# A change to a kernel

A Trainium2 kernel in raw Bass. Each change is traced through the code before it is run; then its result is given, and at the end why.

## The inputs

From the reference program:

~~~python
D_MODEL = 1024
BATCH = 1
SEQ = 256
DEPTH = 1
C_CONV = D_MODEL
K_CONV = 31
HEAD_DIM = 64
N_HEADS = D_MODEL // HEAD_DIM
N_KV_HEADS = N_HEADS // 8
GROUP = N_HEADS // N_KV_HEADS
WINDOW = 128
Q_BLOCK = 128
N_EXPERTS = 32
TOP_K = 4
D_FF = D_MODEL
SWIGLU_LIMIT = 7.0
SWIGLU_ALPHA = 1.702
MOE_BLOCK = 128
EPS = 1e-5
N_GLU = 2 * C_CONV
N_Q = N_HEADS * HEAD_DIM
N_KV = N_KV_HEADS * HEAD_DIM
N_GATE = 2 * D_MODEL
N_IN = N_GLU + N_Q + 2 * N_KV + N_GATE
kernel_name = "hybrid_conformer_swa_sink_alibi_moe"
_drawn_inputs = setup_inputs
def setup_inputs(seed: int = 0) -> dict:
    key = jax.random.key(seed)
    ks = jax.random.split(key, 26)
    f = jnp.float32
    nrm = lambda k, shape, s: jax.random.normal(k, shape, f) * s
    D, F, E = D_MODEL, D_FF, N_EXPERTS
    return {
        "x": nrm(ks[0], (BATCH, SEQ, D), 1.0),
        "g_mix": 1.0 + nrm(ks[1], (D,), 0.05),
        "w_in": nrm(ks[2], (D, N_IN), D ** -0.5),
        "b_in": nrm(ks[3], (N_IN,), 0.02),
        "conv_w": nrm(ks[4], (K_CONV, C_CONV), K_CONV ** -0.5),
        "conv_b": nrm(ks[5], (C_CONV,), 0.02),
        "conv_ln_g": 1.0 + nrm(ks[6], (C_CONV,), 0.05),
        "conv_ln_b": nrm(ks[7], (C_CONV,), 0.02),
        "w_conv_out": nrm(ks[8], (C_CONV, D), C_CONV ** -0.5),
        "b_conv_out": nrm(ks[9], (D,), 0.02),
        "attn_sinks": nrm(ks[10], (N_HEADS,), 0.5),
        "w_attn_out": nrm(ks[11], (N_Q, D), N_Q ** -0.5),
        "b_attn_out": nrm(ks[12], (D,), 0.02),
        "w_out": nrm(ks[13], (D, D), D ** -0.5),
        "g_ffn": 1.0 + nrm(ks[14], (D,), 0.05),
        "w_router": nrm(ks[15], (D, E), D ** -0.5),
        "b_router": nrm(ks[16], (E,), 0.01),
        "w_gate": nrm(ks[17], (E, D, F), D ** -0.5),
        "b_gate": nrm(ks[18], (E, F), 0.02),
        "w_up": nrm(ks[19], (E, D, F), D ** -0.5),
        "b_up": nrm(ks[20], (E, F), 0.02),
        "w_down": nrm(ks[21], (E, F, D), F ** -0.5),
        "b_down": nrm(ks[22], (E, D), 0.02),
        "g_final": 1.0 + nrm(ks[23], (D,), 0.05),
    }
def setup_inputs(seed=0):
    import zlib
    import numpy as np
    out = dict(_drawn_inputs(seed))
    spreads = {}
    factors = {'conv_ln_b': 3.074, 'b_gate': 6.501, 'b_up': 8.0, 'b_down': 6.139}
    for name, (base, spread) in spreads.items():
        noise = np.random.default_rng([zlib.crc32(name.encode()), seed]).standard_normal(out[name].shape)
        drawn = base * np.exp(spread * noise) if base else spread * noise
        out[name] = __import__('jax').numpy.asarray(drawn.astype(out[name].dtype))
    for name, factor in factors.items():
        out[name] = (out[name] * factor).astype(out[name].dtype)
    return out
~~~

## The kernel

This version passes the check below. Parts that the changes do not touch are left out, as marked.

~~~python
import concourse.bass as bass
from concourse import mybir
from contextlib import ExitStack
P = 128
D = 1024
T = 256
TT = T // P
C = D // P
KTAPS = 31
HD = 64
NH = 16
NE = 32
TOPK = 4
CAP = 64
EPS = 1e-5
PARTS = 3
LIMIT = 7.0
# ... lines 18 to 26 left out
NBLK = NE + EXTRA
# ... lines 28 to 34 left out
IN_COLS = GLU_COLS + [N_GLU + COLS * i for i in range((N_Q + N_KV + 2 * D) // COLS)]
NZ = len(IN_COLS)
N_GLUP = len(GLU_COLS)
N_QP = N_Q // COLS
KV_PIECE = N_GLUP + N_QP
GATE0 = KV_PIECE + 1
NO = D // COLS
NW = D // (P * KPP)
CONV0 = NZ
# ... lines 44 to 46 left out
EROWS = 4
EPIECE = EROWS * D
EW = D // (P * EROWS)
MROWS = EW * EROWS
MATRIX = EW * EPIECE
MPE = 3 * EW
# ... lines 53 to 57 left out
LEAD = MPE - 2 * EW
# ... lines 59 to 90 left out
def build(nc, t_in, out):
# ... lines 92 to 96 left out
    with ctx:
        def sb(name, shape, dt=f32):
            return ctx.enter_context(nc.sbuf_tensor(name, shape, dt))
        def sem(name):
            return ctx.enter_context(nc.semaphore(name))
# ... lines 102 to 123 left out
        hT = part(HT0, C, T)
# ... lines 125 to 142 left out
        cwrows = rows_d[0:KTAPS, :]
# ... lines 144 to 146 left out
        ones_h = sb("ones_bf16", [P, P], bf16)
        scales = sb("x_scales", [P, TT, P])
        before = scales[:, 0, 0:P // 2].bitcast(bf16)
# ... lines 150 to 153 left out
        xT, actT = sb("x_columns", [P, 4, 2, CAP])[:], sb("act_columns", [P, 4, 2, CAP])[:]
        yb, xg = sb("y_block", [P, 512])[:], sb("x_block", [P, 512])[:]
        gmin, hidden = sb("gate_clipped", [P, 512])[:], sb("hidden", [P, 512])[:]
        sel, selw = sb("select", [P, TT, CAP])[:], sb("select_weighted", [P, TT, 2 * CAP])[:]
# ... lines 158 to 175 left out
        ehot = sb("expert_onehot", [PARTS * NE, NBLK + 1])
        epart = sb("expert_of_partition", [PARTS * NE, 1])
        bsel = sb("bias_selector", [PARTS * NE, CAP], bf16)
# ... lines 179 to 181 left out
        def over(t, off, *dims):
            flat = t[:]
            if len(t.shape) == 3:
                flat = flat.rearrange("p a b -> p (a b)")
            if len(t.shape) == 4:
                flat = flat.rearrange("p a b c -> p (a b c)")
# ... lines 188 to 190 left out
            ap = flat[:, off:off + n]
# ... lines 192 to 196 left out
        wrt = over(gmin, 0, C, NE)
        ident4, brt, vecs = over(yb, T, NE), over(yb, T + NE, NE), over(yb, T + 2 * NE, VROWS)
        cen = cv
# ... lines 200 to 203 left out
        logit_parts = over(actT, 0, TT, P)
        logits, marked, le = over(hidden, 0, TT, LW), over(hidden, 80, TT, LW), over(hidden, 160, TT, NE)
        first_half = xg.rearrange("p (c s) -> p c s", c=C)
        cnt = over(gmin, 256, NE)
        flag = sb("flags", [P, PASSES - 1, NE])
        wT = yb[PARTS * NE:P, 0:T]
        sig = xg
        uclip = hidden
        bdown = rows_d[PARTS * NE:P, :]
        bgate, bup = bias_h[:, 0:D], bias_h[:, D:2 * D]
        bias_rest = over(xh, 0, 2 * D)[0:PARTS * NE, :]
# ... lines 215 to 220 left out
        pos, blockno, eids, zero96, enum = (part(FURTHER0 + 96, 96), part(FURTHER0 + 192, EXTRA),
                                            part(FURTHER0 + 208, EXTRA), part(FURTHER0 + 224, 96),
                                            part(FURTHER0 + 320, NE))
# ... lines 224 to 229 stand in the diff
        LOGIT_PARTS = [bank[4][:, T + t * P:T + (t + 1) * P] for t in range(TT)]
        RANKS = [bank[3][:, 0:NE], bank[4][:, NE:2 * NE]]
        COUNTS = bank[4][:, 2 * NE:3 * NE]
        FIRST_COLUMNS = [[bank[6][:, c * CAP:(c + 1) * CAP] for c in range(C)],
                         [bank[(5, 7)[c // 4]][:, c % 4 * CAP:(c % 4 + 1) * CAP] for c in range(C)]]
# ... lines 235 to 239 left out
        bgu_loaded, bdown_loaded, gfin_loaded, out_stored = sem("bgu_loaded"), sem("bdown_loaded"), sem("gfin_loaded"), sem("out_stored")
# ... lines 241 to 245 left out
        piece_done = sem("piece_done")
        squares_new, ss_sum, stds_new, rstd_new = sem("squares_new"), sem("ss_sum"), sem("stds_new"), sem("rstd_new")
        consts, gmix_loaded, cw_loaded, s_upper = sem("consts"), sem("gmix_loaded"), sem("cw_loaded"), sem("s_upper")
        bq_ready = sem("bq_ready")
        parts_done, parts_out, ident4_ready = sem("parts_done"), sem("parts_out"), sem("ident4_ready")
        bias_cut, bias_left = sem("bias_cut"), sem("bias_left")
# ... lines 252 to 264 left out
        s_masked, p_ready = sem("s_masked"), sem("p_ready")
        ln_cen, ln_z, silu_ready, sums_ready = sem("ln_cen"), sem("ln_z"), sem("silu_ready"), sem("sums_ready")
# ... lines 267 to 272 stand in the diff
                                                                sem("weights_ready"), sem("wT_out"))
        le_exp, rstd_ready, cnt_out = sem("le_exp"), sem("rstd_ready"), sem("cnt_out")
        n_ready, ov_ready, ov_step = sem("n_ready"), sem("ov_ready"), sem("ov_step")
        sel_ready, gathered, xg_out, xT_done, xT_ready = sem("sel_ready"), sem("gathered"), sem("xg_out"), sem("xT_done"), sem("xT_ready")
        selw_ready, swT_done, swT_out = sem("selw_ready"), sem("swT_done"), sem("swT_out")
        gmin_ready, sig_ready, act_steps, act_ready = sem("gmin_ready"), sem("sig_ready"), sem("act_steps"), sem("act_ready")
        actT_done, actT_out, yb_out = sem("actT_done"), sem("actT_out"), sem("yb_out")
# ... lines 280 to 286 left out
        def in_rows(flat):
            return flat.rearrange("q (p k) -> q p k", k=MROWS)
        def by_eights(flat):
            return flat.rearrange("q (k p) -> q p k", k=MROWS)
        def arrived(eng, n, later=0):
            eng.wait_ge(slot_full[n % SLOTS], 16 * (n // SLOTS + 1) + 16 * later)
        def matrix_rows(n):
            pair = n % PAIRS if n < NM else FURTHER_PAIRS[n - NM]
            return pairs[pair].rearrange("p (k n) -> p k n", k=MROWS)
        block = ctx.enter_context(nc.Block())
        @block.sync
        def _(sp):
            for t in range(TT):
                sp.dma_start(x[:, t, :], t_in["x"][0, t * P:(t + 1) * P, :]).then_inc(x_loaded[t], 16)
            sp.dma_start(vrows[0:C, :], t_in["g_mix"].rearrange("(c p) -> c p", p=P)).then_inc(gmix_loaded, 16)
            def fetch(n, dst, src):
                if n >= SLOTS:
                    sp.wait_ge(piece_done, n - SLOTS + 1)
                sp.dma_start(dst, src).then_inc(slot_full[n % SLOTS], 16)
            w_in = t_in["w_in"].rearrange("(c p) n -> p c n", p=P)
            for n, col in enumerate(IN_COLS):
                fetch(n, by_cols(n), w_in[:, :, col:col + COLS])
            for first, name in ((CONV0, "w_conv_out"), (ATTN0, "w_attn_out")):
                w = t_in[name].rearrange("(c p) n -> p c n", p=P)
                for i in range(NO):
                    fetch(first + i, by_cols(first + i), w[:, :, COLS * i:COLS * (i + 1)])
            w = t_in["w_out"].rearrange("(i k p) n -> i p k n", p=P, k=KPP)
            for i in range(NW):
                fetch(WOUT0 + i, by_rows(WOUT0 + i), w[i])
            def load(n, lo, hi, full, e, j):
                rows = t_in[("w_gate", "w_up", "w_down")[j]].rearrange("e (p k) n -> e p k n", k=MROWS)
                if isinstance(e, int):
                    src = rows[e, :, lo:hi, :].rearrange("p k n -> p (k n)")
                else:
                    src = rows[bass.ds(e, 1), :, lo:hi, :].rearrange("a p k n -> p (a k n)")
# ... lines 322 to 325 left out
            def refill(n, lo, hi):
# ... lines 327 to 329 left out
                else:
                    sp.wait_ge(piece_done, FRONT + EW * was + (hi + EROWS - 1) // EROWS)
                load(n, lo, hi, rows_full[n % PAIRS, lo], *matrix_source(n))
            sp.wait_ge(piece_done, NZ)
            first_rows(0, 0, silu_ready, 2)
            first_rows(0, 4, s_masked, 4)
            first_rows(4, 4, piece_done, CONV0 + 2)
            first_rows(1, 0, piece_done, CONV0 + 4)
            first_rows(5, 4, piece_done, CONV0 + 4)
# ... lines 339 to 355 left out
            with sp.Fori(LOOP0, (WHOLES[-1] + 1) // PAIRS) as cycle:
                for i in range(PAIRS):
                    b, j = divmod(i + 1, 3)
                    sp.wait_ge(piece_done, cycle * (PAIRS * EW) + (FRONT + EW * (i - PAIRS) + EW))
# ... lines 360 to 363 left out
            sp.wait_ge(piece_done, FRONT + EW * (NM - 3))
            sp.dma_start(gfin, t_in["g_final"].partition_broadcast(P)).then_inc(gfin_loaded, 16)
            sp.wait_ge(n_ready, 1)
            n_blocks = sp.value_load(nblk_i[0:1, 0:1], min_val=NE, max_val=NBLK)
            with sp.If(NE < n_blocks):
                sp.wait_ge(ov_ready, 1)
                sp.wait_ge(piece_done, FRONT + NE * MPE)
                with sp.Fori(NE, NBLK) as b:
                    with sp.If(b < n_blocks):
                        e = sp.value_load(eid_i[0:1, bass.ds(b - NE, 1)], min_val=0, max_val=NE - 1)
                        for j in range(3):
                            for half in range(EW):
                                sp.wait_ge(piece_done, b * MPE + (FRONT + EW * j + half - MPE + 1))
# ... lines 377 to 387 left out
        def _(pool):
# ... lines 389 to 400 left out
            step(pool.memset(ones_h[:], 1.0))
# ... lines 402 to 410 left out
            step(pool.iota(iota[:], pattern=[[0, 2], [1, CAP]], base=1, channel_multiplier=0,
# ... lines 412 to 417 left out
            step(pool.memset(ehot[:], 0.0))
            for rows in (slice(0, NE), slice(NE, 2 * NE), slice(2 * NE, 3 * NE)):
                step(pool.affine_select(out=ehot[rows, 0:NE], in_=ehot[rows, 0:NE], compare_op=ALU.not_equal, fill=1.0,
                                        base=0, pattern=[[-1, NE]], channel_multiplier=1))
            pool.dma_start(sinks, t_in["attn_sinks"].partition_broadcast(P)).then_inc(small_loaded, 16)
            pool.dma_start(brt[:], t_in["b_router"].partition_broadcast(P)).then_inc(small_loaded, 16)
            pool.dma_start(geights[:], t_in["g_ffn"].rearrange("(p k) -> p k", k=MROWS)).then_inc(geights_loaded, 16)
            pool.wait_ge(u_zero, 1)
            for i in range(N_GLUP // 2):
                pool.wait_ge(z_out, 2 * i + 2)
                pool.tensor_tensor(u[:, 2 * i:2 * i + 2, KTAPS - 1:], u[:, 2 * i:2 * i + 2, KTAPS - 1:],
                                   sigb[:, i % 2], ALU.mult).then_inc(u_ready, 1)
            pool.wait_ge(cwT, 1)
            for i, name in enumerate(("b_gate", "b_up")):
                for k in range(PARTS):
                    pool.dma_start(bias_rest[k * NE:(k + 1) * NE, i * D:(i + 1) * D], t_in[name]).then_inc(bgu_loaded, 16)
            pool.dma_start(bdown, t_in["b_down"]).then_inc(bdown_loaded, 16)
        @block.scalar
        def _(act):
            act.preload_act_table(ACT.Sqrt)
            act.wait_ge(consts, 3)
            for t in range(TT):
                act.wait_ge(x_loaded[t], 16)
                act.activation(xh[:, t, :], x[:, t, :], ACT.Square, accum_out=ss[:, 0, t:t + 1]).then_inc(squares, 1)
                act.wait_ge(squares, t + 1)
                act.activation(std[:, 0, t:t + 1], ss[:, 0, t:t + 1], ACT.Sqrt, scale=1.0 / D, bias=eps[:, 0:1]).then_inc(stds, 1)
# ... lines 444 to 453 stand in the diff
                act.wait_ge(piece_done, n + 1)
                for j in range(2):
                    last = act.activation(dst[j], bank[n % 3][:, j * T:(j + 1) * T], func,
                                          bias=vec("b_in", IN_COLS[n] // P + j))
                return last.then_inc(z_out, 1)
            for i in range(N_GLUP // 2):
# ... lines 460 to 462 left out
                act.wait_ge(piece_done, 2 * i + 2)
                for j in range(2):
                    last = act.activation(sigb[:, i % 2, j, :], bank[(2 * i + 1) % 3][:, j * T:(j + 1) * T], ACT.Sigmoid,
                                          bias=vec("b_in", IN_COLS[2 * i + 1] // P + j))
                last.then_inc(z_out, 1)
            act.wait_ge(bq_ready, 1)
            for i in range(N_QP):
                act.wait_ge(piece_done, N_GLUP + i + 1)
                for j in range(2):
                    c = 2 * i + j
                    last = act.activation(qT[:, c, :], bank[(N_GLUP + i) % 3][:, j * T:(j + 1) * T], ACT.Identity,
                                          scale=qscale[:, c:c + 1], bias=bq[:, c:c + 1])
                last.then_inc(z_out, 1)
            act.wait_ge(piece_done, KV_PIECE + 1)
            for g in range(2):
                rows = slice(g * HD, (g + 1) * HD)
                act.activation(kpad[rows, g, :], bank[KV_PIECE % 3][rows, 0:T], ACT.Identity,
                               bias=vec("b_in", IN_COLS[KV_PIECE] // P, rows))
            act.activation(vT[:], bank[KV_PIECE % 3][:, T:2 * T], ACT.Identity,
                           bias=vec("b_in", IN_COLS[KV_PIECE] // P + 1)).then_inc(z_out, 1)
# ... lines 483 to 485 left out
            def gate_piece(i):
                evacuate(GATE0 + i, [gates[:, 2 * i + j, :] for j in range(2)])
# ... lines 488 to 499 left out
            def exponentials(q):
                act.wait_ge(s_masked, q + 1)
                for j in range(4):
                    for n, (lo, hi) in enumerate(((0, P), (P, 3 * P))):
                        act.activation(sc[:, q % 2, j, lo:hi], sc[:, q % 2, j, lo:hi], ACT.Exp, scale=SCALE,
                                       bias=sneg[:, q % 2, n, j:j + 1], accum_out=ssum[:, q % 2, n, j:j + 1])
# ... lines 506 to 512 left out
            act.activation(sq, cen[:], ACT.Square).then_inc(ln_sq, 1)
# ... lines 514 to 517 left out
            act.activation(ln_stds, bank[3][:, 0:T], ACT.Sqrt, scale=1.0 / D, bias=eps[:, 0:1]).then_inc(ln_std, 1)
# ... lines 519 to 522 left out
            for c in range(C):
                if c % 4 == 0:
                    act.wait_ge(ln_z, c // 4 + 1)
                act.activation(sq[:, c, :], cen[:, c, :], ACT.Sigmoid, scale=vec("conv_ln_g", c),
                               bias=vec("conv_ln_b", c)).then_inc(ln_sig, 1)
# ... lines 528 to 538 left out
            act.wait_ge(bgu_loaded, 32 * PARTS)
            act.activation(bias_h, bias_rest, ACT.Copy).then_inc(bias_cut, 1)
            for k in range(1, PARTS):
# ... lines 542 to 545 left out
                last.then_inc(bias_cut, 1)
            act.preload_act_table(ACT.Sqrt)
            act.wait_ge(bias_cut, PARTS)
# ... lines 549 to 555 left out
            def new_std(t):
                act.wait_ge(ss_sum, t + 1)
                act.activation(std[:, 1, t:t + 1], ss[:, 1, t:t + 1], ACT.Sqrt, scale=1.0 / D,
                               bias=eps[:, 0:1]).then_inc(stds_new, 1)
# ... lines 560 to 578 left out
            def copy_y(done):
                act.wait_ge(piece_done, done)
                act.activation(yb, DN[:], ACT.Copy).then_inc(yb_out, 1)
            def moe_block(b, then_gather=True, y_before=True, y_after=False):
                act.wait_ge(gmin_ready, b + 1)
                act.activation(sig, gmin, ACT.Sigmoid, scale=ALPHA).then_inc(sig_ready, 1)
                if not then_gather:
                    act.preload_act_table(ACT.Sqrt)
                if then_gather:
                    act.wait_ge(act_steps, 2 * b + 1)
                    copy_xg(b + 1)
                if y_before:
                    copy_y(b * MPE + (FRONT - LEAD + MPE) if then_gather else FRONT + EW * (NM - 2))
                act.wait_ge(actT_done, b + 1)
                act.activation(actT, A[:].rearrange("p (k h s) -> p k h s", k=4, h=2), ACT.Copy).then_inc(actT_out, 1)
                act.wait_ge(swT_done, b + 2)
                act.activation(swT, B[:, 0:T].rearrange("p (t s) -> p t s", t=TT), ACT.Copy).then_inc(swT_out, 1)
                if y_after:
                    copy_y(b * MPE + (FRONT + MPE))
# ... lines 598 to 611 left out
            def square(t, h):
# ... lines 613 to 615 left out
                act.activation((gmin, hidden)[h], Y[t][h][:], ACT.Square, accum_out=ss[:, 2 + h, t:t + 1]).then_inc(squares, 1)
            def y_std(t):
                act.wait_ge(squares_dve, t + 1)
                act.wait_ge(squares, TT + 2 * t + 2)
                act.activation(std[:, 0, t:t + 1], ss[:, 3, t:t + 1], ACT.Sqrt, scale=1.0 / D,
                               bias=ss[:, 1, t:t + 1]).then_inc(stds, 1)
# ... lines 622 to 631 left out
        def _(dv):
# ... lines 633 to 638 left out
            for t in range(TT):
                dv.wait_ge(stds, t + 1)
                step(dv.reciprocal(rstd[:, 0, t:t + 1], std[:, 0, t:t + 1]))
                dv.tensor_scalar(diag[:, t, :], ident[:], rstd[:, 0, t:t + 1], None, ALU.mult).then_inc(diag_ready, 1)
# ... lines 643 to 648 left out
            for c in range(C):
                if c % (C // 2) == 0:
                    dv.wait_ge(xTp, 2 + c // (C // 2))
                dv.scalar_tensor_tensor(hT[:, c, :], bank[3 + c // 2][:, c % 2 * T:(c % 2 + 1) * T],
                                        vecs[:, g0 + c:g0 + c + 1], rstd_row, ALU.mult, ALU.mult).then_inc(hT_ready, 1)
# ... lines 654 to 668 left out
            dv.tensor_tensor(bq, vecs[:, q0:q0 + NH // 2], qscale, ALU.mult).then_inc(bq_ready, 1)
            dv.wait_ge(cw_out, 1)
            dv.wait_ge(vecs_out, 2)
            with dv.Fori(0, C // 2) as i:
                dv.wait_ge(u_ready, i + 1)
                for k in range(KTAPS):
                    for j in range(2):
                        src = u[:, bass.ds(2 * i + j, 1), k:k + T].rearrange("p a t -> p (a t)")
                        dst = cv[:, bass.ds(2 * i + j, 1), :].rearrange("p a t -> p (a t)")
# ... lines 678 to 711 left out
            def out_piece(k, i):
                n = (CONV0, ATTN0)[k] + i
                dv.wait_ge(piece_done, n + 1)
# ... lines 715 to 764 left out
            dv.tensor_scalar(ln_means, bank[3][:, 0:T], 1.0 / D, None, ALU.mult).then_inc(mean_out, 1)
            dv.wait_ge(mean_out, 1)
            dv.tensor_tensor(cen[:], cv[:], ln_means.unsqueeze(1).to_broadcast([P, C, T]), ALU.subtract).then_inc(ln_cen, 1)
# ... lines 768 to 774 left out
            halves = (slice(0, C // 2), slice(C // 2, C))
            for half in halves:
                dv.tensor_tensor(cen[:, half, :], cen[:, half, :], ln_rstds.unsqueeze(1).to_broadcast([P, C // 2, T]),
                                 ALU.mult).then_inc(ln_z, 1)
            dv.wait_ge(ln_z, 2)
            for c in range(C):
                dv.wait_ge(ln_sig, c + 1)
                last = dv.tensor_scalar(cen[:, c, :], cen[:, c, :], vec("conv_ln_g", c), vec("conv_ln_b", c), ALU.mult, ALU.add)
            step(last)
            for half in halves:
                dv.tensor_tensor(cen[:, half, :], cen[:, half, :], sq[:, half, :], ALU.mult).then_inc(silu_ready, 1)
# ... lines 786 to 793 left out
            def bias_less(k):
                dv.wait_ge(bias_cut, k)
                for p in range(k, PARTS):
# ... lines 797 to 799 left out
            for i in range(NO):
# ... lines 801 to 804 left out
                if 1 <= i < PARTS:
                    bias_less(i)
            g1 = VEC["g_ffn"][0]
            def add_residual(t, k):
                lo, hi = NEW_PARTS[t][k]
                if (t, k) == (TT - 1, len(NEW_PARTS[1]) - 1):
                    dv.wait_ge(piece_done, FRONT)
# ... lines 812 to 814 left out
            def gained_columns(t, k):
# ... lines 816 to 818 left out
                dv.tensor_tensor(hfT[t][:, lo // P:lo // P + n, :],
                                 bank[ROUTER_BANKS[t][k]][:, 0:hi - lo].rearrange("p (c s) -> p c s", c=n),
                                 vecs[:, g1 + lo // P:g1 + lo // P + n].unsqueeze(2).to_broadcast([P, n, P]),
                                 ALU.mult).then_inc(hfT_ready, 1)
# ... lines 823 to 834 left out
            def choose(t):
# ... lines 836 to 838 left out
                step(dv.scalar_tensor_tensor(L, LOGITS[t], rstd[:, 1, t:t + 1], brt[:], ALU.mult, ALU.add))
# ... lines 840 to 842 left out
                dv.tensor_tensor(member_h[:, t, :], marked[:, t, 0:NE], L, ALU.not_equal).then_inc(member_ready, 1)
            def ranked(t):
# ... lines 845 to 853 stand in the diff
            for k in range(2):
                gained_columns(0, k)
# ... lines 856 to 869 left out
            def select(b):
                if not isinstance(b, int) or b > 1:
                    dv.wait_ge(gathered, b - 1)
# ... lines 873 to 880 stand in the diff
                ge = geights[:].rearrange("p (h k) -> p k h", h=2).unsqueeze(3).to_broadcast([P, 4, 2, CAP])
                dv.tensor_tensor(xT, G[:].rearrange("p (k h s) -> p k h s", k=4, h=2), ge, ALU.mult).then_inc(xT_ready, 1)
            def first_tokensT():
                dv.wait_ge(geights_loaded, 16)
# ... lines 885 to 891 stand in the diff
                    if c % 4 == 0:
# ... lines 893 to 899 stand in the diff
                for t in range(TT):
                    last = dv.tensor_scalar(selw[:, t, :], iota[:].rearrange("p a s -> p (a s)"), rank[:, t, bass.ds(b, 1)],
# ... lines 902 to 912 stand in the diff
                    tokensT(b + 1)
            first_tokensT()
            for t in range(TT):
                dv.tensor_scalar(scales[:, t, :], ident[:], std[:, 1, t:t + 1], None, ALU.mult).then_inc(scales_ready, 1)
            dv.tensor_tensor(le, logits[:, :, 0:NE], m8[:, :, 0:1].to_broadcast([P, TT, NE]), ALU.subtract).then_inc(le_ready, 1)
            dv.wait_ge(le_exp, 1)
            step(dv.tensor_tensor(le, le, member_h[:], ALU.mult))
            step(dv.reduce_sum(quota[:, 1, :], le, axis=X))
            step(dv.reciprocal(quota[:, 2, :], quota[:, 1, :]))
            dv.tensor_tensor(wts[:, :, 0:NE], le, quota[:, 2, :].unsqueeze(2).to_broadcast([P, TT, NE]),
                             ALU.mult).then_inc(weights_ready, 1)
            dv.wait_ge(cnt_out, 1)
            for k in range(1, PASSES):
                last = dv.tensor_scalar(flag[:, k - 1, :], cnt, float(CAP * k), None, ALU.is_gt)
            step(last)
            step(dv.reduce_sum(nblk_f[:, 0:1], flag.rearrange("p a b -> p (a b)"), axis=X))
# ... lines 929 to 935 stand in the diff
            n_blocks = dv.value_load(nblk_i[0:1, 0:1], min_val=NE, max_val=NBLK)
            with dv.If(NE < n_blocks):
# ... lines 938 to 940 left out
                with dv.Fori(NE, NBLK) as b:
                    with dv.If(b < n_blocks):
                        moe_block(b, lead=0)
            def mean_of_half(t):
                dv.wait_ge(squares, TT + 2 * t + 1)
                dv.tensor_scalar(ss[:, 1, t:t + 1], ss[:, 2, t:t + 1], 1.0 / D, EPS, ALU.mult, ALU.add).then_inc(squares_dve, 1)
# ... lines 947 to 949 left out
            def gained(t, h):
                cols = slice(h * 512, (h + 1) * 512)
                dv.tensor_tensor(ysum[:, t, cols], Y[t][h][:], gfin[:, cols], ALU.mult).then_inc(gain_on, 1)
            def half_out(t, h):
                dv.wait_ge(rstd_ready, t + 1)
                cols = slice(h * 512, (h + 1) * 512)
                dv.scalar_tensor_tensor(ysum[:, t, cols], Y[t][h][:], rstd[:, 0, t:t + 1], gfin[:, cols],
                                        ALU.mult, ALU.mult).then_inc(ysum_ready, 1)
# ... lines 958 to 968 left out
        def _(pe):
            pe.wait_ge(consts, 2)
            def x_columns(t, chunks):
                pe.wait_ge(x_loaded[t], 16)
                for c in chunks:
# ... lines 974 to 987 left out
            def project(n, src, halves=(0, 1), ready=None, ready_by=4, chunks=range(C)):
                arrived(pe, n)
                if n >= 3:
                    m = n - 3
                    if m < NZ:
                        pe.wait_ge(z_out, m + 1)
                    else:
                        pe.wait_ge(y_out, m - NZ + 1)
                w = by_cols(n)
                for j in halves:
                    for c in chunks:
                        if ready is not None and j == 0 and c % ready_by == 0:
                            pe.wait_ge(ready, c // ready_by + 1)
                        last = pe.matmul(bank[n % 3][:, j * T:(j + 1) * T], w[:, c, j * P:(j + 1) * P], src[:, c, :],
                                         start=(c == 0), stop=(c == C - 1))
                if halves[-1] == 1 and chunks[-1] == C - 1:
                    last.then_inc(piece_done, 1)
            def scores(q):
# ... lines 1006 to 1013 left out
                for r, n, j in ((0, 1, 0), (1, 0, 0), (1, 0, 1), (0, 1, 1), (1, 1, 0), (0, 0, 0), (1, 1, 1), (0, 0, 1)):
# ... lines 1015 to 1017 left out
                    dst = bank[4 + r][:, j * T:(j + 1) * T] if n == 1 else bank[3][:, (2 * j + r) * P:(2 * j + r + 1) * P]
                    last = pe.matmul(dst, qT[rows, 2 * q + j, n * P:(n + 1) * P], kpad[rows, q // 2, 0:(n + 1) * P],
# ... lines 1020 to 1034 left out
            def attend(q):
                pe.wait_ge(pt_out, 3 * q + 3)
                kv = slice(q // 2 * HD, (q // 2 + 1) * HD)
                for dst, keys, k, start, stop in ((6, 0, 0, True, True), (7, 0, 1, True, False), (7, 1, 2, False, True)):
                    for par in range(2):
                        probs = pt[:, k, :].rearrange("p (c two s) -> p c two s", c=2, two=2)[:, :, par, :]
                        last = pe.matmul(bank[dst][par * HD:(par + 1) * HD, 0:T], v[:, keys, kv], probs,
# ... lines 1042 to 1047 left out
            project(0, hT, ready=hT_ready, ready_by=1)
# ... lines 1049 to 1051 left out
            project(1, hT)
            pe.wait_ge(cw_loaded, 16)
            for c in range(C):
                last = pe.transpose(bank[7][:, c * KTAPS:(c + 1) * KTAPS], cwrows[:, c * P:(c + 1) * P],
                                    ident[0:KTAPS, 0:KTAPS])
            last.then_inc(cwT, 1)
            for n in range(2, GATE0 + 1):
                project(n, hT)
            pe.wait_ge(z_out, GATE0)
            pe.wait_ge(vecs_out, 2)
            for t in range(TT):
                last = pe.transpose(bank[6][:, t * P:(t + 1) * P], vT[:, t * P:(t + 1) * P], ident[:])
            last.then_inc(vtr, 1)
            scores(0)
# ... lines 1066 to 1073 stand in the diff
            turn_probs(0, (0, 1))
            project(GATE0 + 6, hT, (0,), chunks=FIRST)
            turn_probs(0, (2,))
            project(GATE0 + 6, hT, (0,), chunks=REST)
            sum_over_partitions(1, 2, ln_var)
            attend(0)
            project(GATE0 + 6, hT, (1,))
# ... lines 1081 to 1083 left out
            project(GATE0 + 7, hT)
            attend(1)
            project(CONV0, cen, ready=silu_ready)
            scores(3)
            project(CONV0 + 1, cen)
            turn_probs(2, (0, 1))
            project(CONV0 + 2, cen, (0,), chunks=FIRST)
            turn_probs(2, (2,))
# ... lines 1092 to 1103 stand in the diff
            def residual(t, i, part):
                arrived(pe, WOUT0 + i)
                pe.wait_ge(mixed_ready, i + 1)
# ... lines 1107 to 1133 left out
            def add_x(t, h):
                pe.wait_ge(scales_ready, t + 1)
                pe.matmul(Y[t][h][:], scales[:, t, :], by_eights(xh[:, t, :])[:, h * CAP:(h + 1) * CAP, :], start=False, stop=False)
            def ranks(t):
                pe.wait_ge(member_ready, t + 1)
                if t == 1:
                    pe.matmul(COUNTS, ones_h[:], member_h[:, 0, :], start=True, stop=False)
# ... lines 1141 to 1146 stand in the diff
                for c in columns:
                    last = pe.matmul(FIRST_COLUMNS[t][c], xh[:, t, c * P:(c + 1) * P], sel[:, t, :], start=True, stop=True)
                    if c == C - 1 or (t == 1 and c == 3):
# ... lines 1150 to 1155 left out
            for i in range(NW - 1):
# ... lines 1157 to 1160 left out
                last.then_inc(piece_done, 1)
# ... lines 1162 to 1169 left out
            new_columns(1, 0)
            residual(1, NW - 1, 2).then_inc(piece_done, 1)
            new_columns(1, 1)
# ... lines 1173 to 1181 stand in the diff
            def gather(k):
                pe.wait_ge(sel_ready, k + TT)
                for t in range(TT):
                    for h in range(2):
                        last = pe.matmul(G[h * CAP:(h + 1) * CAP, :], sel[:, t, :], xh[:, t, h * 512:(h + 1) * 512],
# ... lines 1187 to 1193 left out
            def scatter(ends=False):
                for t in range(TT):
                    for h in range(2):
                        rows = slice(h * CAP, (h + 1) * CAP)
                        last = pe.matmul(Y[t][h][:], swT[rows, t, :], yb[rows, :], start=False, stop=ends)
                        if ends:
                            last.then_inc(y_done, 1)
            def row_arrived(n, row, cycle):
                if n >= NM:
                    if row % EROWS == 0:
                        pe.wait_ge(further_full[EW * (n - NM) + row // EROWS], cycle * 16 + (16 - 16 * NE))
# ... lines 1205 to 1215 stand in the diff
                    for k in range(EROWS):
                        row = EROWS * i + k
                        row_arrived(n, row, cycle)
                        if ready is not None:
# ... lines 1220 to 1249 stand in the diff
                    last = pe.transpose(A[:, k * P:(k + 1) * P], hidden.rearrange("q (p k) -> q k p", k=EROWS)[:, k, :],
                                        ident[:])
                last.then_inc(actT_done, 1)
            def turn_weights(b):
                pe.wait_ge(selw_ready, b + 1)
                for t in range(TT):
                    last = pe.transpose(B[:, t * P:(t + 1) * P], selw[:, t, :], ident[:])
                last.then_inc(swT_done, 1)
            def round_of(b, n, cycle=None, x_half=None):
                pe.wait_ge(actT_out, b)
                gate_product(b, n, cycle)
# ... lines 1261 to 1268 stand in the diff
                if x_half is not None:
                    add_x(*x_half)
                pe.wait_ge(yb_out, b)
# ... lines 1272 to 1283 left out
                down_product(b, NM + 2, b)
            def turn_wts():
                pe.wait_ge(weights_ready, 1)
# ... lines 1287 to 1293 stand in the diff
            gather(1)
            turn_act(0)
            tokensT(1)
            turn_weights(0)
            for b in range(1, ROUNDS * LOOP0 + 1):
                round_of(b, 3 * b - 1, x_half=divmod(b - 3, 2) if b >= 3 else None)
            with pe.Fori(LOOP0, (NE - 2) // ROUNDS) as cycle:
                for r in range(ROUNDS):
                    round_of(cycle * ROUNDS + (r + 1), 3 * (LOOP0 * ROUNDS + r + 1) - 1, cycle)
# ... lines 1303 to 1324 left out
_ORDER = ["x", "g_mix", "w_in", "b_in", "conv_w", "conv_b", "conv_ln_g", "conv_ln_b", "w_conv_out", "b_conv_out",
# ... lines 1326 to 1341 left out
~~~

## The check

Each version is built for the chip and then run in the instruction-level simulator with its race detector on. The run must end, and the outputs must be finite and agree with the reference within bounds. A version can fail by a data race, a semaphore race, a deadlock, NaN or inf, wrong values, a read of memory that it has not written, or a refusal by the build. The simulator fills memory that was never written with NaN and refuses most reads of bytes that still belong to an earlier tile.

## Change 1, to the kernel above

~~~diff
--- before.py
+++ after.py
@@ -224,6 +224,7 @@
         bank = [ctx.enter_context(nc.psum_tensor(f"bank{i}", [P, 512], f32)) for i in range(8)]
         Y = [[bank[2 * t + h] for h in range(2)] for t in range(TT)]
         A, B, G, DN = bank[4], bank[5], bank[6], bank[7]
+        FIRST_A, FIRST_B = bank[0], bank[1]
         ROW_BANKS = (7, 2)
         RESIDUAL_BANKS = ((3, 4), (5, 6, 7))
         ROUTER_BANKS = ((2, 3), (5, 6, 7))
@@ -267,6 +268,7 @@
         residual_done = sem("residual_done")
         mean_out = sem("mean_out")
         scales_ready = sem("scales_ready")
+        first_bias = sem("first_bias")
         first_columns, first_out = sem("first_columns"), sem("first_out")
         y_out, mixed_ready, xnew_ready = sem("y_out"), sem("mixed_ready"), sem("xnew_ready")
         hfT_ready, le_ready, member_ready, weights_ready, wT_out = (sem("hfT_ready"), sem("le_ready"), sem("member_ready"),
@@ -444,10 +446,10 @@
             for t in range(TT):
                 act.wait_ge(row_done, t + 1)
                 act.activation(rstd_row[:, t * P:(t + 1) * P], bank[ROW_BANKS[t]][:, 0:P], ACT.Copy).then_inc(row_out, 1)
+            act.dma_start(cwrows, t_in["conv_w"]).then_inc(cw_loaded, 16)
             for name, (row, rows) in VEC.items():
                 if name != "g_mix":
                     act.dma_start(vrows[row:row + rows, :], t_in[name].rearrange("(c p) -> c p", p=P)).then_inc(vecs_loaded, 16)
-            act.dma_start(cwrows, t_in["conv_w"]).then_inc(cw_loaded, 16)
             act.wait_ge(vecs_out, 2)
             act.dma_start(wrt, t_in["w_router"].rearrange("(c p) e -> p c e", p=P)).then_inc(wrt_loaded, 16)
             def evacuate(n, dst, func=ACT.Identity):
@@ -845,9 +847,12 @@
                 dv.wait_ge(rank_done, t + 1)
                 step(dv.scalar_tensor_tensor(rank[:, t, 0:NE], RANKS[t], 1.0, member_h[:, t, :], ALU.add, ALU.mult))
                 dv.tensor_scalar(sel[:, t, :], iota[:, 0, :], rank[:, t, 0:1], None, ALU.is_equal).then_inc(sel_ready, 1)
+            def bias_select(b):
+                return dv.tensor_scalar(bsel[:], ones_h[0:PARTS * NE, 0:CAP], ehot[:, bass.ds(b, 1)], None, ALU.mult)
             dv.wait_ge(bias_cut, PARTS)
             step(dv.memset(logits[:, :, NE:], NONE))
             dv.wait_ge(consts, 20)
+            bias_select(0).then_inc(first_bias, 1)
             for k in range(2):
                 add_residual(0, k)
             new_rstd(0)
@@ -873,8 +878,6 @@
                 for t in range(TT):
                     last = dv.tensor_scalar(sel[:, t, :], iota[:, 0, :], rank[:, t, bass.ds(b, 1)], None, ALU.is_equal)
                 last.then_inc(sel_ready, 1)
-            def bias_select(b):
-                dv.tensor_scalar(bsel[:], ones_h[0:PARTS * NE, 0:CAP], ehot[:, bass.ds(b, 1)], None, ALU.mult)
             def tokensT(b):
                 dv.wait_ge(xT_done, b)
                 bias_select(b)
@@ -885,7 +888,6 @@
                 dv.wait_ge(first_columns, 1)
                 dv.tensor_tensor(first_half, bank[6][:].rearrange("p (c s) -> p c s", c=C),
                                  geights[:].unsqueeze(2).to_broadcast([P, C, CAP]), ALU.mult).then_inc(first_out, 1)
-                bias_select(0)
                 dv.tensor_copy(cnt, COUNTS).then_inc(cnt_out, 1)
                 dv.wait_ge(first_out, 1)
                 for c in range(C):
@@ -893,7 +895,7 @@
                         dv.wait_ge(first_columns, 2 + c // 4)
                     dv.scalar_tensor_tensor(xT[:, c % 4, c // 4, :], FIRST_COLUMNS[1][c], geights[:, c:c + 1],
                                             first_half[:, c, :], ALU.mult, ALU.add).then_inc(xT_ready, 1)
-            def moe_block(b, then_gather=True, lead=LEAD):
+            def moe_block(b, then_gather=True, lead=LEAD, gate=A, up=B):
                 if then_gather:
                     select(b + 1)
                 dv.wait_ge(swT_done, b + 1)
@@ -902,11 +904,11 @@
                                             wts[:, t, bass.ds(b, 1)], ALU.is_equal, ALU.mult)
                 last.then_inc(selw_ready, 1)
                 dv.wait_ge(piece_done, b * MPE + (FRONT - lead + EW))
-                dv.tensor_scalar(gmin, A[:], LIMIT, None, ALU.min).then_inc(gmin_ready, 1)
+                dv.tensor_scalar(gmin, gate[:], LIMIT, None, ALU.min).then_inc(gmin_ready, 1)
                 dv.wait_ge(sig_ready, b + 1)
                 dv.tensor_tensor(gmin, gmin, sig, ALU.mult).then_inc(act_steps, 1)
                 dv.wait_ge(piece_done, b * MPE + (FRONT - lead + 2 * EW) if then_gather else FRONT + EW * (NM - 1))
-                dv.tensor_scalar(uclip, B[:], LIMIT, -LIMIT, ALU.min, ALU.max).then_inc(act_steps, 1)
+                dv.tensor_scalar(uclip, up[:], LIMIT, -LIMIT, ALU.min, ALU.max).then_inc(act_steps, 1)
                 dv.wait_ge(act_steps, 2 * b + 2)
                 dv.scalar_tensor_tensor(hidden, uclip, 1.0, gmin, ALU.add, ALU.mult).then_inc(act_ready, 1)
                 if then_gather:
@@ -929,7 +931,7 @@
             dv.tensor_scalar(nblk_i[:], nblk_f[:, 0:1], float(NE), None, ALU.add).then_inc(n_ready, 1)
             dv.wait_ge(swT_done, 1)
             dv.tensor_copy(wT, DN[PARTS * NE:P, 0:T]).then_inc(wT_out, 1)
-            moe_block(0, lead=0)
+            moe_block(0, lead=0, gate=FIRST_A, up=FIRST_B)
             with dv.Fori(1, NE - 1) as b:
                 moe_block(b)
             moe_block(NE - 1, then_gather=False)
@@ -1066,8 +1068,9 @@
             for i in range(1, 5):
                 project(GATE0 + i, hT)
             sum_over_partitions(0, 1, ln_mean)
+            project(GATE0 + 5, hT, (0,))
             scores(1)
-            project(GATE0 + 5, hT)
+            project(GATE0 + 5, hT, (1,))
             FIRST, REST = range(C // 2), range(C // 2, C)
             pe.wait_ge(cw_out, 1)
             pe.wait_ge(v_out, 1)
@@ -1092,12 +1095,13 @@
             project(CONV0 + 2, cen, (0,), chunks=REST)
             attend(2)
             project(CONV0 + 2, cen, (1,))
+            project(CONV0 + 3, cen, (0,), chunks=FIRST)
             turn_probs(3, (0, 1))
-            project(CONV0 + 3, cen, (0,), chunks=FIRST)
+            project(CONV0 + 3, cen, (0,), chunks=REST)
             turn_probs(3, (2,))
-            project(CONV0 + 3, cen, (0,), chunks=REST)
+            project(CONV0 + 3, cen, (1,), chunks=FIRST)
             attend(3)
-            project(CONV0 + 3, cen, (1,))
+            project(CONV0 + 3, cen, (1,), chunks=REST)
             pe.wait_ge(ot_out, 4)
             for i in range(NO):
                 project(ATTN0 + i, oT)
@@ -1141,6 +1145,12 @@
                     pe.matmul(COUNTS, ones_h[:], member_h[:, 1, :], start=False, stop=True)
                     pe.matmul(RANKS[1], ones_h[:], member_h[:, 0, :], start=True, stop=False)
                 pe.matmul(RANKS[t], before, member_h[:, t, :], start=(t == 0), stop=True).then_inc(rank_done, 1)
+            def in_half(flat, h):
+                return flat[:, h * 512:(h + 1) * 512]
+            def by_half(flat, h):
+                return flat.rearrange("q (p h k) -> q h p k", h=2, k=EROWS)[:, h]
+            def first_biases(dst, bias, h):
+                pe.matmul(dst[h * CAP:(h + 1) * CAP, :], bsel[:], by_half(bias, h), start=True, stop=False)
             def first_gather(t, columns=range(C)):
                 pe.wait_ge(xh_ready, t + 1)
                 pe.wait_ge(sel_ready, t + 1)
@@ -1173,9 +1183,15 @@
             router_logits(1, 0)
             new_columns(1, 2)
             router_logits(1, 1)
+            pe.wait_ge(bias_cut, PARTS)
+            pe.wait_ge(first_bias, 1)
+            first_biases(FIRST_A, bgate, 0)
             router_logits(1, 2)
+            first_biases(FIRST_A, bgate, 1)
+            first_biases(FIRST_B, bup, 0)
             sum_of_parts(1)
             first_gather(0, range(5))
+            first_biases(FIRST_B, bup, 1)
             ranks(1)
             first_gather(0, range(5, C))
             first_gather(1)
@@ -1205,11 +1221,7 @@
                 elif row in dict(parts_of(n)):
                     pe.wait_ge(rows_full[n % PAIRS, row],
                                landed(n, row) if cycle is None else cycle * 16 + (landed(n, row) - 16 * LOOP0))
-            def in_half(flat, h):
-                return flat[:, h * 512:(h + 1) * 512]
-            def by_half(flat, h):
-                return flat.rearrange("q (p h k) -> q h p k", h=2, k=EROWS)[:, h]
-            def product(dst, n, lhs, bias=None, cycle=None, halves=(0, 1), ready=None):
+            def product(dst, n, lhs, bias=None, cycle=None, halves=(0, 1), ready=None, begun=False, between=None):
                 rows = matrix_rows(n)
                 cols = by_half if bias is not None else in_half
                 for i in halves:
@@ -1220,30 +1232,35 @@
                             pe.wait_ge(ready, row + 1)
                         for h in range(2):
                             last = pe.matmul(dst[h * CAP:(h + 1) * CAP, :], lhs(row), cols(rows[:, row, :], h),
-                                             start=(row == 0), stop=(row == MROWS - 1))
+                                             start=(row == 0 and not begun), stop=(row == MROWS - 1))
                         if row in ROWS_USED.get(n, ()):
                             last.then_inc(rows_done, 1)
-                    last.then_inc(piece_done, 1)
-                    if i == 0 and bias is not None:
+                        if k == EROWS - 1:
+                            last.then_inc(piece_done, 1)
+                        if between is not None:
+                            between(row)
+                    if i == 0 and bias is not None and not begun:
                         for h in range(2):
                             pe.matmul(dst[h * CAP:(h + 1) * CAP, :], bsel[:], by_half(bias, h),
                                       start=False, stop=False)
-            def start_y():
-                pe.wait_ge(wT_out, 1)
-                pe.wait_ge(bdown_loaded, 16)
-                for t in range(TT):
-                    for h in range(2):
-                        pe.matmul(Y[t][h][:], wT[:, t * P:(t + 1) * P], bdown[:, h * 512:(h + 1) * 512],
-                                  start=True, stop=False)
+            def start_y(row):
+                if row == 0:
+                    pe.wait_ge(wT_out, 1)
+                    pe.wait_ge(bdown_loaded, 16)
+                if row % 2 == 0:
+                    t, h = divmod(row // 2, 2)
+                    pe.matmul(Y[t][h][:], wT[:, t * P:(t + 1) * P], bdown[:, h * 512:(h + 1) * 512],
+                              start=True, stop=False)
             def gate_product(b, n, cycle=None):
                 if n > 0:
                     pe.wait_ge(xT_ready, b + C)
-                product(A, n, lambda c: xT[:, c % 4, c // 4, :], bgate, cycle, ready=xT_ready if n == 0 else None)
+                product(A if n > 0 else FIRST_A, n, lambda c: xT[:, c % 4, c // 4, :], bgate, cycle,
+                        ready=xT_ready if n == 0 else None, begun=(n == 0))
             def up_product(n, cycle=None):
-                product(B, n, lambda c: xT[:, c % 4, c // 4, :], bup, cycle)
+                product(B if n > 1 else FIRST_B, n, lambda c: xT[:, c % 4, c // 4, :], bup, cycle, begun=(n == 1))
             def down_product(b, n, cycle=None):
                 pe.wait_ge(actT_out, b + 1)
-                product(DN, n, lambda c: actT[:, c % 4, c // 4, :], None, cycle)
+                product(DN, n, lambda c: actT[:, c % 4, c // 4, :], None, cycle, between=start_y if n == 4 else None)
             def turn_act(b):
                 pe.wait_ge(act_ready, b + 1)
                 for k in range(EROWS):
@@ -1261,8 +1278,6 @@
                 pe.wait_ge(swT_out, b)
                 up_product(n + 1, cycle)
                 gather(b + 1)
-                if n + 2 == 4:
-                    start_y()
                 down_product(b - 1, n + 2, cycle)
                 turn_act(b)
                 tokensT(b + 1)
@@ -1287,7 +1302,6 @@
                 for t in range(TT):
                     last = pe.matmul(DN[PARTS * NE:P, t * P:(t + 1) * P], wts[:, t, 0:NE], ident[:], start=True, stop=True)
                 last.then_inc(swT_done, 1)
-            pe.wait_ge(bias_cut, PARTS)
             gate_product(0, 0)
             turn_wts()
             up_product(1)
~~~

### Trace

1. The diff in order.
- New aliases FIRST_A = bank[0], FIRST_B = bank[1]; new semaphore first_bias.
- Scalar queue: the `cwrows` DMA moves ahead of the VEC DMAs.
- Vector: `bias_select` is defined earlier, returns its instruction, and `bias_select(0)` runs before `add_residual(0, 0)` with first_bias + 1.
- `moe_block` gains gate/up; block 0 reads banks 0 and 1.
- TensorE: half 0 of GATE0+5 goes before scores(1); CONV0+3 is cut differently around turn_probs(3) and attend(3).
- Bias matmuls of block 0 are hoisted between router products; `in_half` and `by_half` move up.
- `product` gains begun and between; `start_y` is spread over down product n == 4; the late bias_cut wait moves earlier.

2. Scalar DMA order. `cwrows` is rows_d[0:31], with its own cw_loaded; the VEC loads have vecs_loaded. Nothing waited between the two issues before, so no guard is lost. PE still waits `cw_loaded, 16` before its transposes.

3. GATE0+5. COLS is 256: N_GLUP = 8, N_QP = 4, KV_PIECE = 12, GATE0 = 13, NZ = 21. GATE0+5 is n = 18, bank 0. Half 0 writes columns 0:256 and half 1 columns 256:512. Scores use banks 3 to 5, so does scores(1) disturb the group? No, and half 0 is complete before half 1's start clears bits. piece_done rises once, because `halves[-1] == 1` holds only in the second call. The wait is z_out ≥ 16, evacuation of piece 15, which precedes pieces 16 and 17 that PE has already computed. A cycle would need the scalar queue to put exponentials(1) before that evacuation; lines 506 to 512 and 514 to 517 are left out, and nothing printed shows it.

4. CONV0+3 is n = 24, bank 0. Its wait is `y_out, m - NZ + 1` = 1, the evacuation of CONV0. It now stands before turn_probs(3, (0, 1)). Could vector wait for those transposes before out_piece(0, 0)? The order is in left-out lines 786 to 793, and no printed line shows such a cycle. Chunks 0-3 and 4-7 of each half form one group: start at c = 0, stop at c = 7. attend(3) writes banks 6 and 7, not bank 0. piece_done needs half 1 and chunk 7: one increment, as before.

5. The hoisted selector. Who writes bsel, ones_h and ehot before the first bias matmul? Vector waits `consts, 20` first, the wait that already covered pool's constants, then writes bsel with first_bias + 1. PE waits first_bias ≥ 1 and bias_cut ≥ PARTS (3). The scalar engine makes all three bias_cut increments, and vector itself waited for 3 before the select. Neither depends on the router products, so no cycle arises. The next bsel write, `bias_select(1)`, follows xT_done 1, raised by PE after turn_act(0), so all four bias matmuls are past.

6. Banks 0 and 1 at the hoist. The last projections ATTN0..ATTN0+3 are n = 25..28, banks 1, 2, 0, 1. Vector evacuates them in out_piece before its queue reaches bias_select(0); VectorE is strict FIFO, so first_bias follows those reads, and residual also waits mixed_ready. After that: residual banks 3-7, router 2, 3, 5, 6, 7, logit parts 4, ranks 3 and 4, counts 4, first columns 5, 6, 7. LOGITS is defined in left-out lines; the printed ones put nothing in banks 0 and 1.

7. Group flags. first_biases with h = 0 writes partitions 0:64, h = 1 writes 64:128, start=True each. The Trainium skill's PSUM page gives the zero region as bank × written quadrants, so h = 1 cannot clear h = 0. Gate h = 1 and up h = 0 are in different banks. Then product with begun=True gives start False for rows 0 to 7 and stop at row 7; the later bias matmul is skipped. Each sum gets bias exactly once. by_half views 1024 columns as 128 × 2 × 4 and gives 512 per half, as for the weight rows; lhsT bsel has 96 rows and 64 columns, matching 64 output partitions.

8. Readers in block 0. gmin reads bank 0 after piece_done ≥ FRONT + 2; uclip reads bank 1 after FRONT + 4. PE writes bank 1 while vector reads bank 0: distinct banks. Block 0 still transposes into A (bank 4) after act_ready 1; rank and count reads of bank 4 precede that on vector. B (bank 5) takes turn_weights(0) after turn_act(0), beyond vector's first-column reads.

9. product's counts. piece_done is now raised when k == 3, rows 3 and 7: still two per matrix. rows_done is unchanged. For n > 1 the bias still comes after half 0.

10. start_y. n == 4 occurs in round_of(1, 2), down_product(0, 4). MROWS = 8: rows 0, 2, 4, 6 give (0,0), (0,1), (1,0), (1,1), all four Y banks once with start=True. add_x starts at b = 3, and scatter needs yb_out 1. Banks 0 and 1 had their gmin and uclip reads before act_ready 1, which PE waited for in turn_act(0).

11. The wT_out wait has moved behind row 0's matmuls into DN. Can they overwrite DN[96:128] before vector copies wT? The copy stands ahead of moe_block(0) on the strict FIFO vector queue; act_ready 1 comes from that block, scalar's actT_out 1 needs actT_done 1, and PE waits both before down. The overwrite is ordered behind the copy.

12. wT lies in yb[96:128, 0:256]. copy_y overwrites yb once piece_done shows this down product finished. Its last increment is on row 7; the last start_y matmul is after row 6. Matmuls complete in program order by the TensorE page, so every wT read is over. bdown keeps its own wait at row 0.

13. In round_of(1), gate goes to bank 4 after actT_out 1 and up to bank 5 after swT_out 1, unchanged. The interleaved Y matmuls do not touch DN's bank 7, so its accumulation survives. Banks 2 and 3 take their start_y after the ranks and logits were read.

14. Weighing. The riskiest new access is row 0 of the first down product over DN before the explicit wT_out wait; the act_ready chain closes it. Residual doubt is the earlier y_out and z_out waits against queue orders in left-out lines, which would hang if wrong. The forecast is a pass.

Verdict before the run: it passes the check (chance of passing: 83 in 100).

### Result

The version passed the check. It also gave the right result on a Trainium2 chip.

## Why change 1 passed

A near version failed with a data race:

~~~text
RaceCondition: Single-core race (core 0)
WRITE(y_block) without proper synchronization with prior op READ(y_block) which is PE instruction #807, but this WRITE is only synchronized with PE instructions through #806.
Prior Instruction I-3522 :  PE Matmult out=[dt.float32@bank3_set:[[512, 128], [1, 512]]] in=[dt.float32@conv_w_rows_then_biases_set+98816:[[1024, 32], [1, 512]], dt.float32@y_block_set+49280:[[512, 32], [1, 128]]] start_tensor_calc=True stop_tensor_calc=False tile_size=(32, 128) tile_position=(96, 0) 
[cut]
~~~

From that version to this one:

~~~diff
--- before.py
+++ after.py
@@ -1245,8 +1245,8 @@
                                       start=False, stop=False)
             def start_y(row):
-                if row == 1:
+                if row == 0:
                     pe.wait_ge(wT_out, 1)
                     pe.wait_ge(bdown_loaded, 16)
-                if row % 2 == 1:
+                if row % 2 == 0:
                     t, h = divmod(row // 2, 2)
                     pe.matmul(Y[t][h][:], wT[:, t * P:(t + 1) * P], bdown[:, h * 512:(h + 1) * 512],
~~~

`wT` is `yb[PARTS * NE:P, 0:T]`, so every `start_y` matmul reads y_block, which `copy_y` on the scalar engine then overwrites. For block 1, `copy_y` waits for piece_done ≥ FRONT + 10, a count reached by row 7 of down product n == 4. In `product` that increment comes at `k == EROWS - 1`, and `between(row)` runs after it. A reader issued from `between(7)` therefore lies outside the wait.

With `if row % 2 == 0`, the four Y matmuls follow rows 0, 2, 4 and 6. All are issued before row 7's increment, and the Trainium skill's TensorE page says matmuls start and complete in program order, so the wait covers them.

The near version used `row % 2 == 1`: rows 1, 3, 5 and 7. At row 7, `divmod(3, 2)` gives (1, 1), that is `Y[1][1]` = bank3. The message names just that read: output bank3, 32 rows at tile position 96, and y_block offset 49280 = 96 × 512 + 128, the start of `wT`'s t = 1 columns. Its WRITE is synchronized with PE only through #806, while the read is #807. The writer is likely `copy_y`; #806 is likely row 7's last matmul. The deciding rule comes from code and message: a semaphore wait covers the increment's matmul and those before it, never a later one.

The trace in hindsight. The forecast was right. Step 12 decided it: it placed the last `start_y` matmul after row 6, ahead of row 7's increment, and tied it to `copy_y` overwriting yb. Step 14 ranked the DN overwrite of step 11 as riskiest, but step 12 had already closed the place where the near version broke. 

Steps 3 and 4 left open queue orders in left-out lines for the earlier z_out and y_out waits, and step 6 left the definition of LOGITS open. The simulator pass settles that these neither hang nor race there, and the separate chip run gave the right result.

To carry over. When matmuls are interleaved into a product through a hook that runs after the completion increment, find the last trip on which the hook issues a read and check that it precedes the increment awaited by the next writer of the operand's memory, aliases such as `wT` inside `yb` included.
